# A two-layer modulated transformer trunk with convolution-gated feed-forward blocks

A Trainium2 kernel in raw Bass, and a series of changes to it. Each change is traced through the code, then its result is given.

The sync engine loads weight units into two slots of `w_raw`; the scalar engine copies each into `w_hi`, the vector engine subtracts to get `w_lo`, and the tensor engine sums three products per block of 128 rows into a PSUM bank. In `ffn` a loop of `FB` = 22 iterations runs on the scalar, vector and tensor engines at once. The gate unit goes to `proj[0]` and is copied into `normed`, three convolution taps build `square[:, 0, :]`, a Gelu fills `square[:, 1, :]`, and the vector engine multiplies that by the up unit in `proj[1]` into `h32[:, 0, :]`, which is then split into `gated_hi` and `gated_lo`. In this loop counted semaphores order the engines, with waits computed from the loop index and a start value, such as `base`, for each layer.

## The inputs

The reference program's inputs, by name, type and shape:

~~~text
x: float32 [1, 512, 1024]
c: float32 [1, 1024]
ada_w: float32 [2, 1024, 6144]
ada_b: float32 [2, 6144]
norm_mix_g: float32 [2, 1024]
norm_ffn_g: float32 [2, 1024]
ab_w_in: float32 [1, 1024, 2304]
ab_sinks: float32 [1, 8]
ab_w_out: float32 [1, 1024, 1024]
hg_w_in: float32 [1, 1024, 4096]
hg_lb_gamma: float32 [2, 1024]
hg_onorm_g: float32 [1, 128]
hg_w_out: float32 [1, 1024, 1024]
ffn_w_gate: float32 [2, 1024, 2816]
ffn_w_up: float32 [2, 1024, 2816]
ffn_conv_w: float32 [2, 3, 2816]
ffn_conv_b: float32 [2, 2816]
ffn_w_down: float32 [2, 2816, 1024]
final_g: float32 [1024]
~~~

## The kernel

This version passes the check below. Parts that the changes do not touch are left out, as marked.

~~~python
from contextlib import ExitStack
import concourse.bass as bass
import numpy as np
from concourse import mybir
F32 = mybir.dt.float32
F32R = mybir.dt.float32r
U32 = mybir.dt.uint32
ALU = mybir.AluOpType
ACT = mybir.ActivationFunctionType
AX = mybir.AxisListType
P = 128
SEQ = 512
D = 1024
DC = D // P
TB = SEQ // P
DEPTH = 2
HEAD = 64
SB_HEADS = 8
SW_HEADS = 8
SW_GROUP = 4
CHUNK = 64
HG_HEADS = 8
D_FF = 2816
FB = D_FF // P
EPS = 1e-6
NEG = -1e30
LEVELS = 7
TINY = 1e-19
MODS = 6
UNIT = 1024
SQ, SK, SV, WQ, WK, WV = 0, 4, 8, 12, 16, 17
# ... lines 32 to 49 left out
U_END = U_DOWN1 + FB
HALF = FB // 2
MISC = (
# ... lines 53 to 59 left out
MISC_AT = {name: i for i, name in enumerate(MISC)}
# ... lines 61 to 64 left out
Z_OFF = [0, 512, 896, 1152]
Z_LEN = [SEQ - P * j for j in range(TB)]
Z_ALL = sum(Z_LEN)
def constant_tables():
    s = np.arange(P)[:, None]
    q = np.arange(P)[None, :]
    ident = np.eye(P)
    ones = np.ones((P, P))
    suffix = np.where(s >= q, -1.0, 0.0)
    strict = np.where(s < q, 0.0, NEG)
    bands = []
    for first in (-P, 0):
        gap = s // CHUNK - (q + first) // CHUNK
        bands.append(np.where((gap >= 0) & (gap < 2), -np.abs(s - (q + first)), NEG))
    tables = np.concatenate([ident, ones, suffix, -ones, strict] + bands * 2, axis=1)
    levels = np.zeros((P, LEVELS, 2 * P))
    n = np.arange(2 * P) % 64
# ... lines 82 to 86 left out
def trunk(nc, x, c, ada_w, ada_b, norm_mix_g, norm_ffn_g, ab_w_in, ab_sinks, ab_w_out, hg_w_in,
          hg_lb_gamma, hg_onorm_g, hg_w_out, ffn_w_gate, ffn_w_up, ffn_conv_w, ffn_conv_b,
          ffn_w_down, final_g, tables, level_masks, out):
    with ExitStack() as ctx:
        def sem(name):
            return ctx.enter_context(nc.semaphore(name))
        def sb(name, shape, dt=F32, scope=ctx):
            return scope.enter_context(nc.sbuf_tensor(name, shape, dt))
        def bank(name):
            return ctx.enter_context(nc.psum_tensor(name, [P, 512], F32))
# ... lines 97 to 110 left out
        table = sb("table", [P, 2 * P])
        ident, ones = table[:, 0:P], table[:, P:2 * P]
        small = sb("small", [P, 4, 96])
        mod = sb("mod", [P, DEPTH * MODS, DC])
# ... lines 115 to 117 left out
        with ExitStack() as s0:
            table0 = sb("table0", [P, 2 * P], F32, s0)
            suffix, minus = table0[:, 0:P], table0[:, P:2 * P]
            ident_r = sb("ident_r", [P, P], F32R, s0)
            strict_r = sb("strict_r", [P, P], F32R, s0)
            band_r = sb("band_r", [P, 4 * P], F32R, s0)
# ... lines 124 to 187 left out
        tables_ready = sem("tables_ready")
        small_ready = sem("small_ready")
        cond_exp = sem("cond_exp")
        cond_ready = sem("cond_ready")
# ... lines 192 to 244 left out
        ga_done = sem("ga_done")
        conv_done = sem("conv_done")
        gelu_done = sem("gelu_done")
        gp_done = sem("gp_done")
        gp_hi = sem("gp_hi")
        gp_lo = sem("gp_lo")
# ... lines 251 to 262 left out
        def conv_col(layer, tap, f):
            return small[:, 2 + layer, bass.ds(f + tap * FB, 1)]
        h_base = {"norm0": 0, "o0": 8, "norm1": 16, "norm2": 24, "o1": 32, "norm3": 40}
        def window_block(b, s):
            z = zb[2 * s + b // 2]
            lo, n = ((0, P), (P, 2 * P), (0, 2 * P), (2 * P, 2 * P))[b]
            at = (0, P, 3 * P, 5 * P)[b]
            return z, lo, at, n
# ... lines 271 to 273 left out
            def slot_free(u):
                sp.wait_ge(lo_done, u - 1)
            def load(slot, dst_shape, src):
                a, b = dst_shape
                sp.dma_start(w_raw[:, slot, :].rearrange("p (a b) -> p a b", a=a, b=b),
                             src).then_inc(raw_in[slot], 16)
            def columns(w, at, n=P):
                return w[:, bass.ds(at, n)].rearrange("(k p) n -> p k n", p=P)
            def rows(dst, lo, n, src):
                sp.dma_start(small_nat[lo:lo + n, dst, :], src).then_inc(small_in, 16)
# ... lines 284 to 304 left out
            def out_units(u0, w):
                with sp.Fori(0, DC // 2) as i:
                    for s in range(2):
                        slot_free(u0 + 2 * i + s)
                        load(s, (DC, P), columns(w, i * (2 * P) + P * s))
            def ffn_units(layer, u0):
                with sp.Fori(0, FB) as f:
                    for s, w in enumerate((ffn_w_gate[layer], ffn_w_up[layer])):
                        slot_free(u0 + 2 * f + s)
                        load(s, (DC, P), columns(w, f * P))
            def down_units(layer, u0):
                w = ffn_w_down[layer]
                def one(n, half, slot, u):
                    slot_free(u)
                    src = w[bass.ds(n * (2 * P), 2 * P), half * 512:half * 512 + 512]
                    load(slot, (2, 512), src.rearrange("(k p) n -> p k n", p=P))
# ... lines 321 to 346 left out
            def load(j):
                g, k = divmod(j, DC)
                layer, which = divmod(g, MODS)
                pool.dma_start(ada_raw[:, j % 2, :],
                               ada_w[layer, k * P:(k + 1) * P, which * D:(which + 1) * D]
                               ).then_inc(ada_in[j % 2], 16)
# ... lines 353 to 393 left out
        @block.scalar
        def _(act):
            chain = [0]
            def link(ins):
                chain[0] += 1
                ins.then_inc(act_chain, 1)
                act.wait_ge(act_chain, chain[0])
            def split(u, slot):
                act.wait_ge(raw_in[slot], u * 8 + (16 - 8 * slot))
                if not (isinstance(u, int) and u < 2):
                    act.wait_ge(unit_mm, u - 1)
                nc.scalar.activation(w_hi[:, slot, :], w_raw[:, slot, :], ACT.Copy).then_inc(hi_done, 1)
            def squares(n, dc):
                act.wait_ge(x_new, 8 * n + dc + 1)
                if dc > 2:
                    act.wait_ge(ss_done, 7 * n + dc - 2)
                dst = square[:, dc % 2, :] if dc else sumsq[:]
                nc.scalar.activation(dst, xT[:, dc, :], ACT.Square).then_inc(sq_done, 1)
            def root(n):
                act.wait_ge(misc_full, MISC_AT[f"norm{n}"] + 1)
                nc.scalar.activation(rstd[:], misc[:], ACT.Ln, bias=EPS, scale=1.0 / D).then_inc(misc_free, 1)
                act.wait_ge(misc_free, MISC_AT[f"norm{n}"] + 1)
                nc.scalar.activation(rstd[:], rstd[:], ACT.Exp, scale=-0.5).then_inc(rstd_done, 1)
            def modulated(n):
                base = h_base[f"norm{n}"]
                groups = 6 * (n // 2) + 3 * (n % 2)
                act.wait_ge(mod_ready, n + 1)
                for dc in range(DC):
                    act.wait_ge(normed_done, 8 * n + dc + 1)
                    if base + dc >= 2:
                        act.wait_ge(h_lo, base + dc - 1)
                    a, b = scale_g[:, n, dc:dc + 1], mod[:, groups, dc:dc + 1]
                    src = normed[:, dc % 2, 2:2 + SEQ]
                    nc.scalar.activation(h32[:, dc % 2, :], src, ACT.Identity, bias=b, scale=a)
                    nc.scalar.activation(hT_hi[:, dc, :], src, ACT.Identity, bias=b, scale=a).then_inc(h_hi, 1)
            def heads_hi(which, src, ready):
                for dc in range(DC):
                    ready(dc)
                    nc.scalar.activation(hT_hi[:, dc, :], src[:, dc, :], ACT.Copy).then_inc(h_hi, 1)
            act.wait_ge(small_ready, 4)
            nc.scalar.activation(cond[:, 0, :], c_col, ACT.Exp, scale=-1.0)
            nc.scalar.activation(lower[:, 1, :], lower[:, 0, :], ACT.Exp).then_inc(cond_exp, 1)
            for dc in range(DC):
                squares(0, dc)
            split(0, 0)
            split(1, 1)
            root(0)
            modulated(0)
            u = 0
            n_act = [0]
            for kind, b in STEPS0:
                if kind == "u":
                    split(u + 2, u % 2)
                    if b < WQ:
                        act.wait_ge(unit_mm, u + 1)
                        if SV <= b:
                            if b - SV == 2:
                                act.wait_ge(misc_full, MISC_AT["V4"] + 1)
                            if b - SV == 3:
                                act.wait_ge(misc_full, MISC_AT["V1"] + 1)
                            nc.scalar.activation(vT0[:, (b - SV) % 2, :], proj[u % 2][:], ACT.Copy
                                                 ).then_inc(proj_free[u % 2], 1)
                        elif SK <= b:
                            nc.scalar.activation(k_sb[:, b - SK, :], proj[u % 2][:], ACT.Copy
                                                 ).then_inc(proj_free[u % 2], 1)
                        else:
                            nc.scalar.activation(q_sb[:, b, :], proj[u % 2][:], ACT.Copy, scale=HEAD ** -0.5
                                                 ).then_inc(proj_free[u % 2], 1)
                    u += 1
                elif kind == "A":
                    if b:
                        act.wait_ge(sp_done, 4 * b)
                    for j in range(TB):
                        act.wait_ge(z_full, 4 * b + j + 1)
                        nc.scalar.activation(soft_a[:, Z_OFF[j]:Z_OFF[j] + Z_LEN[j]], zb[j][:, 0:Z_LEN[j]],
                                             ACT.Abs).then_inc(abs_done, 1)
                    act.wait_ge(abs_done, 4 * b + 4)
                    link(nc.scalar.activation(soft_a[:], soft_a[:], ACT.Exp, scale=-1.0))
                    nc.scalar.activation(soft_a[:], soft_a[:], ACT.Ln, bias=1.0).then_inc(log_done, 1)
# ... lines 473 to 482 left out
                                         misc[:].rearrange("p (t n) -> p t n", t=TB), ACT.Copy
                                         ).then_inc(misc_free, 1)
            def window_exp(h):
                s = h % 2
                act.wait_ge(max_done, h + 1)
                p_buf = (soft_a, weights)[s]
                if h < 2:
                    act.wait_ge(pv_done, SB_HEADS)
                else:
                    act.wait_ge(pt_full, 2 * h - 2)
                for b in range(TB):
                    z, lo, at, n = window_block(b, s)
                    nc.scalar.activation(p_buf[:, at:at + n], z[:, lo:lo + n], ACT.Exp,
                                         bias=soft[:, s, 0, b:b + 1], accum_out=soft[:, s, 1, b:b + 1])
                nc.scalar.activation(soft[:, s, 2, :], soft[:, s, 0, :], ACT.Exp, bias=sinks[:, h:h + 1]
                                     ).then_inc(p_done, 1)
            def window_copy(h):
                act.wait_ge(pt_full, 2 * h + 1)
                if h >= 2:
                    act.wait_ge(pv_done, SB_HEADS + h - 1)
                nc.scalar.activation(softplus[:, h % 2, 0:384], zb[2 * (h % 2)][:, 0:384], ACT.Copy
                                     ).then_inc(pt_act, 1)
            window_exp(0)
            for h in range(SW_HEADS):
                if h + 1 < SW_HEADS:
                    window_exp(h + 1)
                window_copy(h)
            heads_hi("o0", oT0, lambda dc: act.wait_ge(o_free, dc + 1))
            def out_units(u0, n):
                for o in range(DC):
                    split(u0 + o + 2, o % 2)
                    squares(n, o)
                root(n)
                modulated(n)
            def ffn(layer, u0, base):
                with act.Fori(0, FB) as f:
                    u = u0 + 2 * f
                    split(u + 2, 0)
                    act.wait_ge(unit_mm, u + 1)
                    nc.scalar.activation(normed[:, 0, 2:2 + SEQ], proj[0][:], ACT.Copy
                                         ).then_inc(proj_free[0], 1)
                    act.wait_ge(conv_done, base + f + 1)
                    nc.scalar.activation(square[:, 1, :], square[:, 0, :], ACT.Gelu_apprx_tanh,
                                         bias=conv_col(layer, 3, f)).then_inc(gelu_done, 1)
                    split(u + 3, 1)
                    act.wait_ge(gp_done, base + f + 2)
                    nc.scalar.activation(gated_hi[layer][:, bass.ds(f, 1), :].rearrange("p a n -> p (a n)"),
                                         h32[:, 0, :], ACT.Copy).then_inc(gp_hi, 1)
            def down(u0, n, last=False):
                with act.Fori(0, HALF // 2) as i:
                    for s in range(2):
                        split(u0 + 2 * i + (2 + s), s)
                split(u0 + HALF + 1, 0)
                split(u0 + HALF + 2, 1)
                for q in range(4):
                    squares(n, q)
                with act.Fori(0, HALF // 2 - 1) as i:
                    for s in range(2):
                        split(u0 + HALF + 3 + 2 * i + s, s)
                if not last:
                    split(u0 + FB, 0)
                    split(u0 + FB + 1, 1)
                for q in range(4, DC):
                    squares(n, q)
                root(n)
                if not last:
                    modulated(n)
            out_units(U_OUT0, 1)
            ffn(0, U_FFN0, 0)
            down(U_DOWN0, 2)
            u = U_IN1
            for h in range(HG_HEADS + 1):
                p = h - 1
                if h < HG_HEADS:
                    split(u + 2, 0)
                    act.wait_ge(unit_mm, u + 1)
                    if h:
                        act.wait_ge(misc_full, MISC_AT[f"val{p}"] + 1)
                    nc.scalar.activation(vT1[:], proj[0][:], ACT.Copy).then_inc(proj_free[0], 1)
                if h:
                    act.wait_ge(misc_full, MISC_AT[f"val{p}"] + 1)
                    nc.scalar.activation(v_nat1[:], misc[:].rearrange("p (t n) -> p t n", t=TB), ACT.Copy
                                         ).then_inc(misc_free, 1)
                    act.wait_ge(misc_full, MISC_AT[f"key{p}"] + 1)
                    nc.scalar.activation(key_nat[:], misc[:, 0:384].rearrange("p (t n) -> p t n", t=3),
# ... lines 568 to 618 left out
        def _(dve):
            chain = [0]
            def link(ins):
                chain[0] += 1
                ins.then_inc(dve_chain, 1)
                dve.wait_ge(dve_chain, chain[0])
            def split(u, slot):
                dve.wait_ge(hi_done, u + 1)
                nc.vector.tensor_tensor(w_lo[:, slot, :], w_raw[:, slot, :], w_hi[:, slot, :].bitcast(F32),
                                        ALU.subtract).then_inc(lo_done, 1)
            def add_squares(n, dc):
                if dc:
                    dve.wait_ge(sq_done, 8 * n + dc + 1)
                    if 7 * n + dc - 1:
                        dve.wait_ge(ss_done, 7 * n + dc - 1)
                    nc.vector.tensor_tensor(sumsq[:], sumsq[:], square[:, dc % 2, :], ALU.add).then_inc(ss_done, 1)
            def normalise(n):
                base = h_base[f"norm{n}"]
                dve.wait_ge(rstd_done, n + 1)
                for dc in range(DC + 1):
                    if dc < DC:
                        if dc >= 2:
                            dve.wait_ge(h_hi, base + dc - 1)
                        nc.vector.tensor_tensor(normed[:, dc % 2, 2:2 + SEQ], xT[:, dc, :], rstd[:], ALU.mult
                                                ).then_inc(normed_done, 1)
                    if dc:
                        low(base, dc - 1, h32[:, (dc - 1) % 2, :])
            def low(base, dc, src):
                dve.wait_ge(h_hi, base + dc + 1)
                nc.vector.tensor_tensor(hT_lo[:, dc, :], src, hT_hi[:, dc, :].bitcast(F32), ALU.subtract
                                        ).then_inc(h_lo, 1)
            def mod_group(g):
                dve.wait_ge(misc_full, MISC_AT[f"mod{g}"] + 1)
                nc.vector.tensor_tensor(mod[:, g, :], misc[:, 0:DC], bias_col[:, g * DC:(g + 1) * DC], ALU.add
                                        ).then_inc(misc_free, 1)
                dve.wait_ge(misc_free, MISC_AT[f"mod{g}"] + 1)
                if g % 3 == 1:
                    nc.vector.scalar_tensor_tensor(out=scale_g[:, g // 3, :], in0=mod[:, g, :], scalar=1.0,
                                                   in1=norm_g[g // 3], op0=ALU.add, op1=ALU.mult
                                                   ).then_inc(mod_ready, 1)
            dve.wait_ge(small_in, 16 * 11)
            dve.wait_ge(const_in, 64)
            for i in range(4):
                dve.wait_ge(misc_full, MISC_AT[f"small{i}"] + 1)
                nc.vector.tensor_copy(small[:, i, :], misc[:, 0:96]).then_inc(misc_free, 1)
            dve.wait_ge(misc_free, 4)
            nc.vector.tensor_copy(ident_r[:], ident).then_inc(gp_done, 1)
            nc.vector.tensor_copy(strict_r[:], table2[:, 0:P]).then_inc(small_ready, 1)
            nc.vector.tensor_copy(band_r[:], table2[:, P:5 * P]).then_inc(small_ready, 1)
            nc.vector.memset(normed[:, 0, 0:2], 0.0).then_inc(small_ready, 1)
            nc.vector.tensor_tensor(lower[:, 0, :], gamma[0], gamma[1], ALU.subtract).then_inc(small_ready, 1)
            dve.wait_ge(cond_exp, 1)
            link(nc.vector.tensor_scalar(cond[:, 1, :], cond[:, 0, :], 1.0, None, ALU.add))
            link(nc.vector.reciprocal(cond[:, 0, :], cond[:, 1, :]))
            nc.vector.tensor_tensor(cond[:, 2, :], c_col, cond[:, 0, :], ALU.mult).then_inc(cond_ready, 1)
            link(nc.vector.tensor_scalar(lower[:, 0, :], lower[:, 1, :], 1.0, None, ALU.add))
            link(nc.vector.reciprocal(lower[:, 1, :], lower[:, 0, :]))
            link(nc.vector.tensor_scalar(lower[:, 2, :], lower[:, 1, :], -1.0, 1.0, ALU.mult, ALU.add))
            for h in range(SW_HEADS):
                nc.vector.tensor_scalar(slope_r[:, h, :], ident, 2.0 ** (-8.0 * (h + 1) / SW_HEADS), None,
                                        ALU.mult).then_inc(tables_ready, 1)
            dve.wait_ge(cond_ready, 1)
            def ada_block(j):
                g, k = divmod(j, DC)
                dve.wait_ge(ada_in[j % 2], 16 * (j // 2 + 1))
                acc, raw, scale = ada_sum[:, g, :], ada_raw[:, j % 2, :], cond[:, 2, k:k + 1]
                if k == 0:
                    nc.vector.tensor_scalar(acc, raw, scale, None, ALU.mult).then_inc(ada_used, 1)
                else:
                    dve.wait_ge(ada_used, j)
                    nc.vector.scalar_tensor_tensor(out=acc, in0=raw, scalar=scale, in1=acc, op0=ALU.mult,
                                                   op1=ALU.add).then_inc(ada_used, 1)
            def x_block(dc):
                dve.wait_ge(xt_full, dc + 1)
                nc.vector.tensor_copy(xT[:, dc, :], zb[dc % 4][:]).then_inc(x_new, 1)
            for dc in range(DC):
                ada_block(dc)
                x_block(dc)
                if dc:
                    add_squares(0, dc - 1)
            add_squares(0, DC - 1)
            split(0, 0)
            split(1, 1)
            for k in range(DC):
                ada_block(DC + k)
            mod_group(0)
# ... lines 705 to 739 left out
            def window_max(h):
                s = h % 2
                for b in range(TB):
                    z, lo, _, n = window_block(b, s)
                    dve.wait_ge(sw_full, 2 * h + 1 + b // 2)
                    link(nc.vector.tensor_reduce(soft[:, s, 3, b:b + 1], z[:, lo:lo + n], AX.X, ALU.max))
                nc.vector.tensor_scalar(soft[:, s, 0, :], soft[:, s, 3, :], sinks[:, h:h + 1], -1.0,
                                        ALU.max, ALU.mult).then_inc(max_done, 1)
            def window_norm(h):
                s = h % 2
                dve.wait_ge(p_done, h + 1)
                link(nc.vector.tensor_tensor(soft[:, s, 3, :], soft[:, s, 1, :], soft[:, s, 2, :], ALU.add))
                link(nc.vector.reciprocal(soft[:, s, 2, :], soft[:, s, 3, :]))
                p_buf = (soft_a, weights)[s]
                for b in range(TB):
                    _, _, at, n = window_block(b, s)
                    nc.vector.tensor_scalar(p_buf[:, at:at + n], p_buf[:, at:at + n], soft[:, s, 2, b:b + 1],
                                            None, ALU.mult).then_inc(p_norm, 1)
            def window_copy(h):
                dve.wait_ge(pt_full, 2 * h + 2)
                if h >= 2:
                    dve.wait_ge(pv_done, SB_HEADS + h - 1)
                nc.vector.tensor_copy(softplus[:, h % 2, 384:896], zb[2 * (h % 2) + 1][:]).then_inc(pt_dve, 1)
            window_max(0)
            for h in range(SW_HEADS):
                window_norm(h)
                if h + 1 < SW_HEADS:
                    window_max(h + 1)
                window_copy(h)
                if h % 2:
                    dve.wait_ge(pv_done, SB_HEADS + h + 1)
                    nc.vector.tensor_copy(oT0[:, 4 + h // 2, :], obank[:]).then_inc(o_free, 1)
            for dc in range(DC):
                low(h_base["o0"], dc, oT0[:, dc, :])
            def out_units(u0, n, gate):
                for o in range(DC):
                    split(u0 + o + 2, o % 2)
                    if o == 0 and gate == 2:
                        mod_group(2)
                    dve.wait_ge(unit_mm, u0 + o + 1)
                    nc.vector.scalar_tensor_tensor(out=xT[:, o, :], in0=proj[o % 2][:],
                                                   scalar=mod[:, gate, o:o + 1], in1=xT[:, o, :],
                                                   op0=ALU.mult, op1=ALU.add).then_inc(x_new, 1)
                    add_squares(n, o)
                if n == 1:
                    for g in (3, 4, 5):
                        mod_group(g)
                normalise(n)
            def ffn(layer, u0, base):
                lc = chain[0]
                with dve.Fori(0, FB) as f:
                    u = u0 + 2 * f
                    split(u + 2, 0)
                    dve.wait_ge(proj_free[0], FREE0_FFN[layer] + f + 1)
                    nc.vector.tensor_scalar(square[:, 0, :], normed[:, 0, 0:SEQ], conv_col(layer, 0, f), None,
                                            ALU.mult).then_inc(dve_chain, 1)
                    dve.wait_ge(dve_chain, lc + 2 * f + 1)
                    nc.vector.scalar_tensor_tensor(out=square[:, 0, :], in0=normed[:, 0, 1:1 + SEQ],
                                                   scalar=conv_col(layer, 1, f), in1=square[:, 0, :],
                                                   op0=ALU.mult, op1=ALU.add).then_inc(dve_chain, 1)
                    dve.wait_ge(dve_chain, lc + 2 * f + 2)
                    nc.vector.scalar_tensor_tensor(out=square[:, 0, :], in0=normed[:, 0, 2:2 + SEQ],
                                                   scalar=conv_col(layer, 2, f), in1=square[:, 0, :],
                                                   op0=ALU.mult, op1=ALU.add).then_inc(conv_done, 1)
                    dve.wait_ge(unit_mm, u + 2)
                    dve.wait_ge(gelu_done, base + f + 1)
                    nc.vector.tensor_tensor(h32[:, 0, :], proj[1][:], square[:, 1, :], ALU.mult
                                            ).then_inc(gp_done, 1)
                    split(u + 3, 1)
                    dve.wait_ge(gp_hi, base + f + 1)
                    at = gated_lo[layer][:, bass.ds(f, 1), :].rearrange("p a n -> p (a n)")
                    hi = gated_hi[layer][:, bass.ds(f, 1), :].rearrange("p a n -> p (a n)")
                    nc.vector.tensor_tensor(at, h32[:, 0, :], hi.bitcast(F32), ALU.subtract
                                            ).then_inc(gp_lo, 1)
                chain[0] += 2 * FB
            def down(u0, n, gate, last=False):
                def half_out(half, u):
                    dve.wait_ge(unit_mm, u)
                    for q in range(4):
                        dc = 4 * half + q
                        nc.vector.scalar_tensor_tensor(out=xT[:, dc, :], in0=zb[q][:],
                                                       scalar=mod[:, gate, dc:dc + 1], in1=xT[:, dc, :],
                                                       op0=ALU.mult, op1=ALU.add).then_inc(x_new, 1)
                with dve.Fori(0, HALF // 2) as i:
                    for s in range(2):
                        split(u0 + 2 * i + (2 + s), s)
                split(u0 + HALF + 1, 0)
                half_out(0, u0 + HALF)
                split(u0 + HALF + 2, 1)
                for q in range(4):
                    add_squares(n, q)
                with dve.Fori(0, HALF // 2 - 1) as i:
                    for s in range(2):
                        split(u0 + HALF + 3 + 2 * i + s, s)
                if not last:
                    split(u0 + FB, 0)
                    split(u0 + FB + 1, 1)
                half_out(1, u0 + FB)
                for q in range(4, DC):
                    add_squares(n, q)
# ... lines 840 to 849 left out
            for h in range(HG_HEADS + 1):
# ... lines 851 to 854 left out
                if h:
                    dve.wait_ge(misc_full, MISC_AT[f"diag{p}"] + 1)
                    nc.vector.tensor_tensor(
                        scores[:].rearrange("p (t n) -> p t n", t=TB), misc[:].rearrange("p (t n) -> p t n", t=TB),
                        ident.unsqueeze(1).to_broadcast([P, TB, P]), ALU.mult).then_inc(misc_free, 1)
                    dve.wait_ge(misc_free, MISC_AT[f"diag{p}"] + 1)
                    dve.wait_ge(lev_full, p + 1)
# ... lines 862 to 959 left out
        def _(pe):
            def mm(dst, weights_ap, moving, start=False, stop=False):
                return nc.tensor.matmul(dst, weights_ap, moving, start=start, stop=stop,
                                        skip_group_check=True)
            def misc_wait(name):
                if MISC_AT[name]:
                    pe.wait_ge(misc_free, MISC_AT[name])
            def parts_ready(u):
                pe.wait_ge(hi_done, u + 1)
                pe.wait_ge(lo_done, u + 1)
            def unit(u, slot, dst, h_from=None):
                parts_ready(u)
                for k in range(DC):
                    if h_from is not None:
                        pe.wait_ge(h_lo, h_from + k + 1)
                    at = slice(k * P, (k + 1) * P)
                    mm(dst, w_hi[:, slot, at], hT_hi[:, k, :], start=(k == 0))
                    mm(dst, w_hi[:, slot, at], hT_lo[:, k, :])
                    last = mm(dst, w_lo[:, slot, at], hT_hi[:, k, :], stop=(k == DC - 1))
                last.then_inc(unit_mm, 1)
            def norm_sum(n):
                pe.wait_ge(ss_done, 7 * n + 7)
                misc_wait(f"norm{n}")
                mm(misc[:], ones, sumsq[:], True, True).then_inc(misc_full, 1)
            def mod_sum(g):
                if g < 2:
                    pe.wait_ge(ada_used, DC * (g + 1))
                else:
                    pe.wait_ge(sum_pool, (DC - 1) * (g - 1))
                misc_wait(f"mod{g}")
                for dc in range(DC):
                    last = mm(misc[:, dc:dc + 1], ada_sum[:, g % 4, dc * P:(dc + 1) * P], ones[:, 0:1],
                              True, True)
                last.then_inc(misc_full, 1)
            pe.wait_ge(const_in, 64)
            pe.wait_ge(small_in, 16 * 11)
            for i, n in enumerate((96, 96, 96, 96)):
                misc_wait(f"small{i}")
                nc.tensor.transpose(misc[:, 0:n], small_nat[0:n, i, :], ident[0:n, 0:n]).then_inc(misc_full, 1)
            pe.wait_ge(x_in, 16)
            for dc in range(DC):
                if dc >= 4:
                    pe.wait_ge(x_new, dc - 3)
                for t in range(TB):
                    last = nc.tensor.transpose(zb[dc % 4][:, t * P:(t + 1) * P],
                                               x_nat[:, t, dc * P:(dc + 1) * P], ident)
                last.then_inc(xt_full, 1)
            norm_sum(0)
            mod_sum(0)
            mod_sum(1)
            def tile_in(b):
                n = UNITS0.index(b)
                pe.wait_ge(proj_free[n % 2], n // 2 + 1)
            pe.wait_ge(tables_ready, SW_HEADS)
            u = 0
            for kind, b in STEPS0:
# ... lines 1016 to 1020 left out
                elif kind == "T":
                    tile_in(SV + b)if b < 4 else tile_in(WV)
                    misc_wait(f"V{b}")
                    for t in range(TB):
                        last = nc.tensor.transpose(misc[:, t * P:(t + 1) * P],
                                                   vT0[:, b % 2, t * P:(t + 1) * P], ident)
                    last.then_inc(misc_full, 1)
                elif kind == "A":
# ... lines 1029 to 1031 left out
                    for j in range(TB):
                        if b:
                            pe.wait_ge(wt_done, 4 * (b - 1) + j + 1)
                        mm(zb[j][:, 0:Z_LEN[j]], k_sb[r, hp, j * P:(j + 1) * P], q_sb[r, hp, j * P:SEQ],
                           start=True)
                        mm(zb[j][:, 0:P], ident_r[:], strict_r[:], stop=True).then_inc(z_full, 1)
                elif kind == "B":
                    pe.wait_ge(sp_done, 4 * b + 4)
# ... lines 1040 to 1073 left out
            def window_transposes(h):
                pe.wait_ge(p_norm, 4 * h + 4)
                p_buf = (soft_a, weights)[h % 2]
                for i in range(7):
                    z, at = (zb[2 * (h % 2)], i) if i < 3 else (zb[2 * (h % 2) + 1], i - 3)
                    last = nc.tensor.transpose(z[:, at * P:(at + 1) * P], p_buf[:, i * P:(i + 1) * P], ident)
                    if i in (2, 6):
                        last.then_inc(pt_full, 1)
            def window_values(h):
                s, g = h % 2, h // SW_GROUP
                r = slice(HEAD * s, HEAD * s + HEAD)
                v_at = slice(4 * P + HEAD * g, 4 * P + HEAD * g + HEAD)
                pe.wait_ge(pt_act, h + 1)
                pe.wait_ge(pt_dve, h + 1)
                if s == 0:
                    pe.wait_ge(o_free, 4 + h // 2)
                for b in range(TB):
                    _, _, at, n = window_block(b, s)
                    blocks = [b] if b == 0 else [b - 1, b]
                    for i, kb in enumerate(blocks):
                        last = mm(obank[r, b * P:(b + 1) * P], v_nat0[:, kb, v_at],
                                  softplus[:, s, at + i * P:at + (i + 1) * P], start=(b == 0), stop=(kb == b))
                last.then_inc(pv_done, 1)
            window_logits(0)
            for h in range(SW_HEADS):
                if h + 1 < SW_HEADS:
                    window_logits(h + 1)
                window_transposes(h)
                window_values(h)
            def out_units(u0, n, base):
                for o in range(DC):
                    if o == 0 and n == 1:
                        mod_sum(2)
                    if o >= 2:
                        pe.wait_ge(x_new, 8 * n + o - 1)
                    elif n == 1:
                        pe.wait_ge(proj_free[o], FREE_OUT0)
                    else:
                        pe.wait_ge((proj_free[0], g_done)[o], (FREE0_FFN[1], HG_HEADS)[o])
                    unit(u0 + o, o % 2, proj[o % 2][:], base if o == 0 else None)
                if n == 1:
                    for g in (3, 4, 5):
                        mod_sum(g)
                norm_sum(n)
            def ffn(layer, u0, base, h_from):
                with pe.Fori(0, FB) as f:
                    pe.wait_ge(proj_free[0], FREE0_FFN[layer] + f)
                    unit(u0 + 2 * f, 0, proj[0][:], h_from)
                    pe.wait_ge(gp_done, base + f + 1)
                    unit(u0 + 2 * f + 1, 1, proj[1][:])
            def down(layer, u0, n):
                def one(u, slot, block, first=False, last_one=False):
                    parts_ready(u)
                    for k in range(2):
                        hi = gated_hi[layer][:, bass.ds(block + k, 1), :].rearrange("p a n -> p (a n)")
                        lo = gated_lo[layer][:, bass.ds(block + k, 1), :].rearrange("p a n -> p (a n)")
                        for q in range(4):
                            at = slice(k * 512 + q * P, k * 512 + (q + 1) * P)
                            if first and k == 0 and u > u0:
                                pe.wait_ge(x_new, 8 * n + q + 1)
                            mm(zb[q][:], w_hi[:, slot, at], hi, start=first and k == 0)
                            mm(zb[q][:], w_hi[:, slot, at], lo)
                            last = mm(zb[q][:], w_lo[:, slot, at], hi, stop=last_one and k == 1)
                    last.then_inc(unit_mm, 1)
                pe.wait_ge(gp_lo, FB * (layer + 1))
                one(u0, 0, 0, first=True)
                one(u0 + 1, 1, 2)
                with pe.Fori(1, HALF // 2) as i:
                    for s in range(2):
                        one(u0 + 2 * i + s, s, 4 * i + 2 * s)
                one(u0 + HALF - 1, 0, FB - 2, last_one=True)
                one(u0 + HALF, 1, 0, first=True)
                with pe.Fori(0, HALF // 2 - 1) as i:
                    for s in range(2):
                        one(u0 + HALF + 1 + 2 * i + s, s, 4 * i + 2 * s + 2)
                one(u0 + FB - 2, 0, FB - 4)
                one(u0 + FB - 1, 1, FB - 2, last_one=True)
                norm_sum(n)
            out_units(U_OUT0, 1, h_base["o0"])
            ffn(0, U_FFN0, 0, h_base["norm1"])
            for g in range(6, 10):
                mod_sum(g)
            down(0, U_DOWN0, 2)
            u = U_IN1
            for h in range(HG_HEADS + 1):
                p = h - 1
                if h < HG_HEADS:
                    pe.wait_ge(proj_free[0], FREE0_IN1 + 2 * h)
                    unit(u, 0, proj[0][:], h_base["norm2"] if h == 0 else None)
                if h:
                    pe.wait_ge(proj_free[0], FREE0_IN1 + 2 * p + 1)
                    misc_wait(f"val{p}")
                    for t in range(TB):
                        last = nc.tensor.transpose(misc[:, t * P:(t + 1) * P], vT1[:, t * P:(t + 1) * P], ident)
                    last.then_inc(misc_full, 1)
                    pe.wait_ge(lk_done, (LEVELS + 1) * p + 1)
                    misc_wait(f"key{p}")
                    for t in range(TB - 1):
                        last = nc.tensor.transpose(misc[:, t * P:(t + 1) * P],
                                                   level_k[:, LEVELS, t * P:(t + 1) * P], ident)
                    last.then_inc(misc_full, 1)
                if h < HG_HEADS:
# ... lines 1176 to 1227 left out
            for dc in range(DC):
# ... lines 1229 to 1231 left out
                for t in range(TB):
                    last = nc.tensor.transpose(zb[dc % 4][:, t * P:(t + 1) * P],
                                               h32[:, dc % 2, t * P:(t + 1) * P], ident)
                last.then_inc(fin_full, 1)
_INS = ["x", "c", "ada_w", "ada_b", "norm_mix_g", "norm_ffn_g", "ab_w_in", "ab_sinks", "ab_w_out",
        "hg_w_in", "hg_lb_gamma", "hg_onorm_g", "hg_w_out", "ffn_w_gate", "ffn_w_up", "ffn_conv_w",
        "ffn_conv_b", "ffn_w_down", "final_g"]
def kernel(**inputs):
# ... lines 1240 to 1245 left out
    args = [nc.dram_tensor(name, a.shape, mybir.dt.from_np(a.dtype), kind="ExternalInput").ap()
            for name, a in arrays.items()]
    result = nc.dram_tensor("result", (1, SEQ, D), F32, kind="ExternalOutput").ap()
# ... lines 1249 to 1252 left out
~~~

## The check

Each version is built for the chip and then run in the instruction-level simulator with its race detector on. The run must end, and the outputs must be finite and agree with the reference within bounds. A version can fail by a data race (a PSUM bank conflict among them), a semaphore race, a deadlock, NaN or inf, wrong values, a read of memory that it has not written, or a refusal by the build. The simulator fills memory that was never written with NaN and refuses most reads of bytes that still belong to an earlier tile.

## Change 1, to the kernel above

~~~diff
--- before.py
+++ after.py
@@ -430,7 +430,7 @@
                 for dc in range(DC):
                     ready(dc)
                     nc.scalar.activation(hT_hi[:, dc, :], src[:, dc, :], ACT.Copy).then_inc(h_hi, 1)
-            act.wait_ge(small_ready, 4)
+            act.wait_ge(small_ready, 5)
             nc.scalar.activation(cond[:, 0, :], c_col, ACT.Exp, scale=-1.0)
             nc.scalar.activation(lower[:, 1, :], lower[:, 0, :], ACT.Exp).then_inc(cond_exp, 1)
             for dc in range(DC):
@@ -525,7 +525,7 @@
                     nc.scalar.activation(square[:, 1, :], square[:, 0, :], ACT.Gelu_apprx_tanh,
                                          bias=conv_col(layer, 3, f)).then_inc(gelu_done, 1)
                     split(u + 3, 1)
-                    act.wait_ge(gp_done, base + f + 2)
+                    act.wait_ge(gp_done, base + f + 1)
                     nc.scalar.activation(gated_hi[layer][:, bass.ds(f, 1), :].rearrange("p a n -> p (a n)"),
                                          h32[:, 0, :], ACT.Copy).then_inc(gp_hi, 1)
             def down(u0, n, last=False):
@@ -662,7 +662,7 @@
                 dve.wait_ge(misc_full, MISC_AT[f"small{i}"] + 1)
                 nc.vector.tensor_copy(small[:, i, :], misc[:, 0:96]).then_inc(misc_free, 1)
             dve.wait_ge(misc_free, 4)
-            nc.vector.tensor_copy(ident_r[:], ident).then_inc(gp_done, 1)
+            nc.vector.tensor_copy(ident_r[:], ident).then_inc(small_ready, 1)
             nc.vector.tensor_copy(strict_r[:], table2[:, 0:P]).then_inc(small_ready, 1)
             nc.vector.tensor_copy(band_r[:], table2[:, P:5 * P]).then_inc(small_ready, 1)
             nc.vector.memset(normed[:, 0, 0:2], 0.0).then_inc(small_ready, 1)
@@ -1119,7 +1119,7 @@
                 with pe.Fori(0, FB) as f:
                     pe.wait_ge(proj_free[0], FREE0_FFN[layer] + f)
                     unit(u0 + 2 * f, 0, proj[0][:], h_from)
-                    pe.wait_ge(gp_done, base + f + 1)
+                    pe.wait_ge(gp_done, base + f)
                     unit(u0 + 2 * f + 1, 1, proj[1][:])
             def down(layer, u0, n):
                 def one(u, slot, block, first=False, last_one=False):
~~~

The increment on the `ident_r` copy moves from `gp_done` to `small_ready`, the scalar engine's wait on `small_ready` rises to 5, and both `gp_done` waits in `ffn` drop by one. Two things are to be checked: whether `proj[1]` is overwritten only after the previous iteration's product has read it, and whether the scalar engine copies `h32[:, 0, :]` only after the same iteration's product has written it.

With the move, the printed increments of `gp_done` are those of the product `nc.vector.tensor_tensor(h32[:, 0, :], proj[1][:], square[:, 1, :], ALU.mult`. The total loses one at the start and both waits lose one, so each still names the same product in either layer. In layer 0, `base + f` counts products 0 to f - 1, so the second `unit` writes `proj[1]` after product f - 1 has read it. For f = 0 the earlier reader is block 7 of `out_units`: `norm_sum(1)` has waited for `ss_done` 14, whose last add follows `x_new` 16 from that block.

The scalar engine's `base + f + 1` needs product f, which writes `h32[:, 0, :]`. The vector engine waits for `gp_hi` before the next product overwrites it.

`small_ready` gets five increments, all placed before `dve.wait_ge(cond_exp, 1)`, so none depends on the raised wait. The tensor engine reads `ident_r` after `tables_ready` reaches 8; those increments follow `cond_exp`, which follows all five, the `ident_r` copy included.

Verdict: it passes the check.

Result: the version passed the check.

## Change 2, to the kernel above

~~~diff
--- before.py
+++ after.py
@@ -1119,7 +1119,7 @@
                 with pe.Fori(0, FB) as f:
                     pe.wait_ge(proj_free[0], FREE0_FFN[layer] + f)
                     unit(u0 + 2 * f, 0, proj[0][:], h_from)
-                    pe.wait_ge(gp_done, base + f + 1)
+                    pe.wait_ge(gp_done, base + f)
                     unit(u0 + 2 * f + 1, 1, proj[1][:])
             def down(layer, u0, n):
                 def one(u, slot, block, first=False, last_one=False):
~~~

In the tensor engine's `ffn`, the `gp_done` wait before the second `unit` goes from `base + f + 1` to `base + f`, with the `ident_r` increment left on `gp_done`. Two things are to be checked: whether the product of iteration `f - 1` has read `proj[1]` before that `unit` overwrites it, and whether the `lo_done` wait in `parts_ready` implies that this product has finished.

The `ident_r` copy adds 1 to `gp_done` and each product adds 1, so in layer 0 the count is f + 1 after product f - 1. A wait for `base + f` passes with product f - 2, or with the copy alone at f = 1. This count no longer covers the read of `proj[1]` by product f - 1.

`unit(u0 + 2 * f + 1, 1, proj[1][:])` begins with `parts_ready`, which waits for `lo_done` to reach u0 + 2f + 2 before any matmul. The vector engine's `split` adds 1 per unit, in unit order, and unit u0 + 2f + 1 belongs to `split(u + 3, 1)` of iteration f - 1. In that loop the line stands after product f - 1. The Trainium skill's page on PSUM states that the vector queue is strict FIFO and that an attached increment fires on completion, so this `lo_done` count implies that product f - 1 has read `proj[1]`.

At f = 0 the earlier reader is block 7 of `out_units`, and `norm_sum(n)` has waited for the `ss_done` add that follows it.

Verdict: it passes the check.

Result: the version passed the check.

## Change 3, on top of change 1

This one passes the check and is taken as given; later changes start from it.

~~~diff
--- before.py
+++ after.py
@@ -519,6 +519,7 @@
                     u = u0 + 2 * f
                     split(u + 2, 0)
                     act.wait_ge(unit_mm, u + 1)
+                    act.wait_ge(conv_done, base + f)
                     nc.scalar.activation(normed[:, 0, 2:2 + SEQ], proj[0][:], ACT.Copy
                                          ).then_inc(proj_free[0], 1)
                     act.wait_ge(conv_done, base + f + 1)
@@ -791,6 +792,7 @@
                     u = u0 + 2 * f
                     split(u + 2, 0)
                     dve.wait_ge(proj_free[0], FREE0_FFN[layer] + f + 1)
+                    dve.wait_ge(gelu_done, base + f)
                     nc.vector.tensor_scalar(square[:, 0, :], normed[:, 0, 0:SEQ], conv_col(layer, 0, f), None,
                                             ALU.mult).then_inc(dve_chain, 1)
                     dve.wait_ge(dve_chain, lc + 2 * f + 1)
~~~

## Change 4, on top of change 3

~~~diff
--- before.py
+++ after.py
@@ -792,7 +792,6 @@
                     u = u0 + 2 * f
                     split(u + 2, 0)
                     dve.wait_ge(proj_free[0], FREE0_FFN[layer] + f + 1)
-                    dve.wait_ge(gelu_done, base + f)
                     nc.vector.tensor_scalar(square[:, 0, :], normed[:, 0, 0:SEQ], conv_col(layer, 0, f), None,
                                             ALU.mult).then_inc(dve_chain, 1)
                     dve.wait_ge(dve_chain, lc + 2 * f + 1)
~~~

The vector engine's `gelu_done` wait at `base + f`, ahead of the first convolution tap in `ffn`, is removed. Two things are to be checked: whether the previous iteration's `gelu_done` wait before the product already keeps `square[:, 0, :]` from being overwritten while the Gelu reads it, and whether earlier accesses of `square[:, 0, :]` have ended when each layer's first iteration writes it.

The Gelu of iteration f - 1 reads `square[:, 0, :]` on the scalar engine and then raises `gelu_done` to `base + f`. The vector engine waits for that same value before product f - 1, through `dve.wait_ge(gelu_done, base + f + 1)` with the index one lower. The first tap of iteration f comes later in the same vector stream, so the Gelu has read the buffer before the tap overwrites it. The removed wait repeated a count already passed.

At f = 0 of layer 0 the removed wait asked for 0 and ordered nothing. The earlier accesses there are blocks 2, 4 and 6 of `squares(1, dc)` on the scalar engine and their reads in `add_squares`. Each add waits for `sq_done`. `normalise(1)` then waits for `rstd_done` 2, which follows `norm_sum(1)` and its wait for `ss_done` 14, so all the adds have ended. Entering layer 1, the removed wait could ask for at most the 22 Gelus of layer 0, which had been waited for before its product 21, so it added no order there either. Both places hold from the remaining waits.

Verdict: it passes the check.

Result: the version passed the check.
